# A change to a kernel

A Trainium2 kernel in Tile for eight cores. Each change is traced through the code before it is run; then its result is given, and at the end why.

## The inputs

From the reference program:

~~~python
D_MODEL = 1024
BATCH = 1
SEQ = 256
DEPTH = 2
ATT_HEADS = 8
ATT_KV_HEADS = 2
HEAD_DIM = 64
WINDOW = 128
ATT_BLOCK = 128
ATT_WIDTH = ATT_HEADS * HEAD_DIM
KV_WIDTH = ATT_KV_HEADS * HEAD_DIM
CONV_WIDTH = 512
CONV_K = 3
POOL_SIZES = (2, 4, 8, 16)
POOL_GROUP = 128
POOL_WIDTH = 512
SGU_GROUPS = 4
SGU_CHUNK = 128
SGU_WIDTH = 512
SGU_GROUP = SGU_WIDTH // SGU_GROUPS
N_BRANCH = 4
BRANCH_WIDTH = 512
IN_COLS = ATT_WIDTH + 2 * KV_WIDTH + 3 * CONV_WIDTH + POOL_WIDTH + 2 * SGU_WIDTH + N_BRANCH * D_MODEL
FFN_HIDDEN = 2816
N_EXPERTS = 8
TOP_K = 2
N_DENSE = (DEPTH + 1) // 2
N_MOE = DEPTH // 2
RMS_EPS = 1e-6
NEG_INF = -1e30
kernel_name = "hybrid_gated_multimixer_moe_trunk"
_drawn_inputs = setup_float32
def setup_float32(seed: int = 0) -> dict:
    key = jax.random.key(0)
    ks = jax.random.split(key, 24)
    nrm = lambda k, shape, scale: jax.random.normal(k, shape, jnp.float32) * scale
    gain = lambda k, shape: 1.0 + 0.05 * jax.random.normal(k, shape, jnp.float32)
    return {
        "x": nrm(ks[0], (BATCH, SEQ, D_MODEL), 1.0),
        "ln_mix_g": gain(ks[1], (DEPTH, D_MODEL)),
        "w_in": nrm(ks[2], (DEPTH, D_MODEL, IN_COLS), D_MODEL ** -0.5),
        "attn_sinks": nrm(ks[3], (DEPTH, ATT_HEADS), 1.0),
        "conv_w": nrm(ks[4], (DEPTH, CONV_K, CONV_WIDTH), CONV_K ** -0.5),
        "pool_w": nrm(ks[5], (DEPTH, len(POOL_SIZES), POOL_GROUP, POOL_GROUP), POOL_GROUP ** -0.5),
        "pool_scale": gain(ks[6], (DEPTH, POOL_WIDTH)),
        "sgu_w": nrm(ks[7], (DEPTH, SGU_GROUPS, SGU_CHUNK, SGU_CHUNK), SGU_CHUNK ** -0.5),
        "sgu_b": gain(ks[8], (DEPTH, SGU_GROUPS, SGU_CHUNK)),
        "w_branch": nrm(ks[9], (DEPTH, N_BRANCH, BRANCH_WIDTH, D_MODEL), BRANCH_WIDTH ** -0.5),
        "w_out": nrm(ks[10], (DEPTH, D_MODEL, D_MODEL), D_MODEL ** -0.5),
        "ln_ffn_g": gain(ks[11], (DEPTH, D_MODEL)),
        "dense_w_gate": nrm(ks[12], (N_DENSE, D_MODEL, FFN_HIDDEN), D_MODEL ** -0.5),
        "dense_w_up": nrm(ks[13], (N_DENSE, D_MODEL, FFN_HIDDEN), D_MODEL ** -0.5),
        "dense_w_down": nrm(ks[14], (N_DENSE, FFN_HIDDEN, D_MODEL), FFN_HIDDEN ** -0.5),
        "router_w": nrm(ks[15], (N_MOE, D_MODEL, N_EXPERTS), D_MODEL ** -0.5),
        "router_b": nrm(ks[16], (N_MOE, N_EXPERTS), 0.01),
        "moe_w_gate": nrm(ks[17], (N_MOE, N_EXPERTS, D_MODEL, FFN_HIDDEN), D_MODEL ** -0.5),
        "moe_w_up": nrm(ks[18], (N_MOE, N_EXPERTS, D_MODEL, FFN_HIDDEN), D_MODEL ** -0.5),
        "moe_w_down": nrm(ks[19], (N_MOE, N_EXPERTS, FFN_HIDDEN, D_MODEL), FFN_HIDDEN ** -0.5),
        "ln_final_g": gain(ks[20], (D_MODEL,)),
    }
def setup_float32(seed=0):
    import zlib
    import numpy as np
    out = dict(_drawn_inputs(seed))
    spreads = {}
    factors = {'attn_sinks': 2.871, 'router_b': 6.418}
    for name, (base, spread) in spreads.items():
        noise = np.random.default_rng([zlib.crc32(name.encode()), seed]).standard_normal(out[name].shape)
        drawn = base * np.exp(spread * noise) if base else spread * noise
        out[name] = __import__('jax').numpy.asarray(drawn.astype(out[name].dtype))
    for name, factor in factors.items():
        out[name] = (out[name] * factor).astype(out[name].dtype)
    return out
def setup_inputs():
    return {k: jnp.asarray(v).astype(jnp.bfloat16) for k, v in setup_float32(0).items()}
~~~

## The kernel

This version passes the check below.

~~~python
import ml_dtypes
import numpy as np
import concourse.bass as bass
from concourse import mybir
F32 = mybir.dt.float32
BF = mybir.dt.bfloat16
ALU = mybir.AluOpType
ACTF = mybir.ActivationFunctionType
AX = mybir.AxisListType
D = 1024
S = 256
IN_COLS = 7936
COL_Q, COL_K, COL_V, COL_C, COL_P, COL_U, COL_SV, COL_G = 0, 512, 640, 768, 2304, 2816, 3328, 3840
FH = 352
EH = 2816
NHT = 22
CAP = 96
EPS = 1e-6
ALL = ("core_a", "core_b", "hbm")
PAIR = ("core_a", "core_b")
def input_shard_spec():
    return {
        "attn_sinks": (None, ALL),
        "conv_w": (None, None, ALL),
        "pool_w": (None, PAIR, None, "hbm"),
        "pool_scale": (None, ALL),
        "sgu_w": (None, PAIR, None, None),
        "sgu_b": (None, PAIR, None),
        "w_branch": (None, "hbm", None, PAIR),
        "w_out": (None, None, ALL),
        "ln_ffn_g": (None, ALL),
        "dense_w_gate": (None, None, ALL),
        "dense_w_up": (None, None, ALL),
        "dense_w_down": (None, ALL, None),
        "moe_w_gate": (None, ALL, None, None),
        "moe_w_up": (None, ALL, None, None),
        "moe_w_down": (None, ALL, None, None),
    }
def _tables():
    p = np.arange(128)[:, None]
    f = np.arange(128)[None, :]
    ident = (p == f).astype(np.float32)
    neg = -1e30
    m_prev = np.where(f > p, 0.0, neg)
    m_cur = np.where(f <= p, 0.0, neg)
    amask = np.concatenate([m_cur, m_prev, m_cur], axis=1)
    upper = (p <= f).astype(np.float32)
    strict = (p < f).astype(np.float32)
    tab = np.concatenate([ident, amask, upper, strict], axis=1)
    bands = []
    t = np.arange(256)[None, :]
    s = np.arange(256)[:, None]
    for w in (2, 4, 8, 16):
        cnt = np.minimum(t + 1, w)
        m = ((s <= t) & (s > t - w)) / cnt - (s == t)
        bands.append(np.concatenate([m[:128, :128], m[:128, 128:], m[128:, 128:]], axis=1))
    bands = np.concatenate(bands, axis=1)
    f32 = np.broadcast_to(np.arange(256)[None, :], (128, 256))
    sel = np.concatenate([np.broadcast_to(np.eye(8)[e][None, :], (128, 8)) for e in range(8)], axis=1)
    return (tab.astype(ml_dtypes.bfloat16), bands.astype(ml_dtypes.bfloat16),
            np.ascontiguousarray(f32, dtype=np.float32), np.ascontiguousarray(sel, dtype=np.float32))
def kernel(tc, ins, outs):
    nc = tc.nc
    out = outs[0]
    pe, dve, act, pool_e, sp = nc.tensor, nc.vector, nc.scalar, nc.gpsimd, nc.sync
    pid = sp.partition_id()
    tab_np, bands_np, f32_np, sel_np = _tables()
    tab_d = nc.inline_tensor(tab_np, name="tab_c")
    bands_d = nc.inline_tensor(bands_np, name="bands_c")
    f32_d = nc.inline_tensor(f32_np, name="f32_c")
    sel_d = nc.inline_tensor(sel_np, name="sel_c")
    import contextlib
    es = contextlib.ExitStack()
    ET = mybir.EngineType
    with es:
        cst = es.enter_context(tc.sbuf_pool(name="cst", bufs=1))
        exch = es.enter_context(tc.sbuf_pool(name="exch", bufs=1))
        wts = es.enter_context(tc.sbuf_pool(name="wts", bufs=1))
        wk = es.enter_context(tc.sbuf_pool(name="wk", bufs=1))
        wk2 = es.enter_context(tc.sbuf_pool(name="wk2", bufs=2))
        ps = es.enter_context(tc.psum_pool(name="ps", bufs=1))
        cnt = [0]
        def T(pool, shape, dt=BF, name=None, tag=None, **kw):
            cnt[0] += 1
            nm = f"{name}_{cnt[0]}"
            return pool.tile(shape, dt, name=nm, tag=tag or nm, **kw)
        def mm(dt=F32, shape=None):
            return T(ps, shape or [128, 512], dt, name="mm", tag="mm", bufs=4)
        def sm(dt=F32, shape=None):
            return T(ps, shape or [128, 512], dt, name="sm", tag="sm", bufs=2)
        r_br = T(exch, [128, 8, 256], name="r_br")
        r_mg = T(exch, [128, 2, 8, 256], name="r_mg")
        r_x = T(exch, [128, 8, 256], name="r_x")
        r_st = T(exch, [128, 8, 2], F32, name="r_st")
        r_a2a = T(exch, [128, 8, 256], name="r_a2a")
        r_y = r_mg[:].rearrange("p i r f -> p (i r f)")[:, 0:1024].rearrange("p (r f) -> p r f", r=8)
        r_f = r_br[:]
        AG = dict(repeat="R p f -> S p R f")
        A2A = dict(rearrange="R p S f -> S p R f")
        NSEM = 18
        cc = es.enter_context(tc.collective(replica_groups=[list(range(8))],
                                            shared_outs=[r_br[:], r_mg[:], r_x[:], r_st[:], r_a2a[:]], sems=NSEM))
        nsem = [0]
        es.enter_context(tc.manual_schedule(engines={ET.PE, ET.DVE, ET.Activation, ET.Pool, ET.SP}))
        def send(dst, src, kind):
            sem = cc.sems[nsem[0]]
            nsem[0] += 1
            n = cc.remote_dma_broadcast_einops(dst, src, remote_sem=sem, **kind)
            return sem, n, dst
        def land(tok):
            cc.wait_inc(tok[0], tok[1], acquire=[tok[2]])
        SYNC = mybir.DependencyInfo(mybir.DependencyClass.Sync, mybir.DependencyReason.DATA)
        def load(out_, in_, gate=None):
            i = sp.dma_start(out=out_, in_=in_)
            if gate is not None:
                tc.add_manual_dep(i.ins, gate.ins.name, SYNC, reason="load order")
        def mul(out_, a, b):
            return dve.tensor_tensor(out=out_, in0=a, in1=b, op=ALU.mult)
        XT = 45056 + 19 * 4096
        xin = T(wts, [128, 2, D], name="xin", offset=XT + 4096)
        for b in range(2):
            load(xin[:, b], ins["x"][0, b * 128:b * 128 + 128])
        tab = T(cst, [128, 768], name="tab")
        ident, amask, upper, strict = tab[:, 0:128], tab[:, 128:512], tab[:, 512:640], tab[:, 640:768]
        act.dma_start(out=tab[:], in_=tab_d[:, :])
        gmix = T(cst, [128, 8], name="gmix")
        act.dma_start(out=gmix[:], in_=ins["ln_mix_g"][0].rearrange("(k p) -> p k", p=128),
                      allow_slow_non_contiguous=True)
        ones = T(cst, [128, 128], name="ones")
        dve.memset(ones[:], 1.0)
        onesf = T(cst, [128, 128], F32, name="onesf")
        dve.memset(onesf[:], 1.0)
        identf = T(cst, [128, 128], F32, name="identf")
        W_FFN = 24 * 1024 + 512
        WGU = 22 * 2048
        class MixW:
            pass
        def proj_tiles(w):
            w.w1 = T(wts, [128, 8, 384], name="w1", offset=0)
            w.w2 = T(wts, [128, 8, 256], name="w2", offset=6144)
        def rest_tiles(w):
            w.w3 = T(wts, [128, 8, 2, 256], name="w3", offset=10240)
            w.wb = T(wts, [128, 8, 256], name="wb", offset=18432)
            w.wo = T(wts, [128, 8, 128], name="wo", offset=22528)
        queue = []
        def feed(n, gate=None):
            for _ in range(n):
                queue.pop(0)(gate)
        def load_proj(w, l):
            src = ins["w_in"][l].rearrange("(k p) c -> p k c", p=128)
            def cols(dst, off, n):
                queue.append(lambda gate: load(dst, src[:, :, bass.ds(off, n)], gate))
            cols(w.w1[:, :, 0:64], pid * 64 + COL_Q, 64)
            cols(w.w1[:, :, 128:192], (pid // 4) * 64 + COL_K, 64)
            cols(w.w1[:, :, 64:128], pid * 64 + COL_C, 64)
            cols(w.w1[:, :, 192:256], pid * 64 + (COL_C + 512), 64)
            cols(w.w2[:, :, 0:64], (pid // 4) * 64 + COL_V, 64)
            cols(w.w2[:, :, 64:192], (pid // 2) * 128 + COL_P, 128)
            cols(w.w2[:, :, 192:256], pid * 64 + COL_SV, 64)
            cols(w.w1[:, :, 320:384], pid * 64 + (COL_C + 1024), 64)
            cols(w.w1[:, :, 256:320], pid * 64 + COL_U, 64)
        def load_gates(w, l, j, gate=None):
            src = ins["w_in"][l].rearrange("(k p) c -> p k c", p=128)
            load(w.w3[:, :, j, :],
                 src[:, :, bass.ds((pid % 2) * 2048 + (pid // 2) * 256 + (COL_G + j * 1024), 256)], gate)
        def load_branch(w, l, j, gate=None):
            load(w.wb[64 * j:64 * j + 64], ins["w_branch"][l, j].rearrange("(r p) c -> p r c", p=64), gate)
        def load_out(w, l, gate=None):
            load(w.wo[:], ins["w_out"][l].rearrange("(k p) c -> p k c", p=128), gate)
        mw0 = MixW()
        proj_tiles(mw0)
        rest_tiles(mw0)
        load_proj(mw0, 0)
        feed(9)
        load_gates(mw0, 0, 0)
        load_gates(mw0, 0, 1)
        load_branch(mw0, 0, 0)
        load_branch(mw0, 0, 1)
        load_out(mw0, 0)
        ppid = pool_e.partition_id()
        snk = T(cst, [128, 2], name="snk")
        pool_e.dma_start(out=snk[:], in_=ins["attn_sinks"].rearrange("l h -> h l").broadcast_to([128, 2]),
                         allow_slow_non_contiguous=True)
        convw = T(cst, [128, 2, 3], name="convw")
        pool_e.dma_start(out=convw[64:128], in_=ins["conv_w"].rearrange("l j c -> c l j"),
                         allow_slow_non_contiguous=True)
        sgw = T(cst, [128, 2, 128], name="sgw")
        pool_e.dma_start(out=sgw[:], in_=ins["sgu_w"].rearrange("l g t s -> t (l g) s"))
        sgb = T(cst, [1, 2, 128], name="sgb")
        pool_e.dma_start(out=sgb[:], in_=ins["sgu_b"].rearrange("l g t -> g l t"))
        bands = T(cst, [128, 384], name="bands")
        pool_e.dma_start(out=bands[:], in_=bands_d[:, bass.ds((ppid // 2) * 384, 384)])
        plw = T(cst, [128, 2, 64], name="plw")
        pool_e.dma_start(out=plw[:], in_=ins["pool_w"].rearrange("l g c d -> c (l g) d"))
        pls = T(cst, [64, 2], name="pls")
        pool_e.dma_start(out=pls[:], in_=ins["pool_scale"].rearrange("l c -> c l"), allow_slow_non_contiguous=True)
        xown = T(cst, [128, 2, 128], name="xown")
        gow = T(cst, [128, 4], name="gow")
        sel = T(cst, [128, 8], F32, name="sel")
        rw = T(cst, [128, 8, 8], name="rw")
        rb = T(cst, [128, 8], name="rb")
        gfin = T(cst, [128, 128], name="gfin")
        iota = T(cst, [128, 256], F32, name="iota")
        def late_params(gate):
            load(xown[:], ins["x"][0].rearrange("(b p) d -> p b d", p=128)[:, :, bass.ds(pid * 128, 128)], gate)
            sp.dma_start(out=gow[:, 0:2], in_=ins["ln_ffn_g"].rearrange("l p -> p l"), allow_slow_non_contiguous=True)
            sp.dma_start(out=gow[:, 2:3], in_=ins["ln_mix_g"][1:2].rearrange("l p -> p l")[bass.ds(pid * 128, 128)],
                         allow_slow_non_contiguous=True)
        def router_params(gate):
            load(sel[:], sel_d[:, bass.ds(pid * 8, 8)], gate)
            load(rw[:], ins["router_w"][0].rearrange("(k p) e -> p k e", p=128), gate)
            load(rb[:], ins["router_b"].broadcast_to([128, 8]), gate)
            load(gfin[:], ins["ln_final_g"][None, :][:, bass.ds(pid * 128, 128)].broadcast_to([128, 128]), gate)
            load(iota[:], f32_d[:, :], gate)
        late_params(None)
        negid = T(cst, [128, 128], name="negid")
        iotm = T(cst, [128, 256], F32, name="iotm")
        mhalf = T(cst, [128, 2], F32, name="mhalf")
        pool_e.memset(mhalf[:], -0.5)
        zpad = T(cst, [128, 258], name="zpad")
        pool_e.memset(zpad[:], 0.0)
        scrap = T(ps, [128, 512], F32, name="scrap", tag="scrap")
        def warm(n, after=None):
            for _ in range(n):
                pe.matmul(scrap[:], lhsT=ident, rhs=tab[:, 128:640], start=True, stop=True)
        gmixf = T(cst, [128, 8], F32, name="gmixf")
        dve.tensor_copy(gmixf[:], gmix[:])
        dve.tensor_copy(identf[:], ident)
        ssq = T(cst, [128, 2], F32, name="ssq")
        x0g = T(wts, [128, 8, 256], name="x0g", offset=XT + 8192)
        for b in range(2):
            junk = T(wts, [128, D], name="junk", offset=XT + b * 2048)
            act.activation(junk[:], xin[:, b], ACTF.Square, accum_out=ssq[:, b:b + 1])
        for k in range(0, 8, 2):
            tp = mm(BF, [128, 1024])
            for kk in range(2):
                for b in range(2):
                    pe.transpose(tp[:, kk * 256 + b * 128:kk * 256 + b * 128 + 128],
                                 xin[:, b, (k + kk) * 128:(k + kk + 1) * 128], ident)
            for kk in range(2):
                if kk:
                    act.activation(x0g[:, k + kk], tp[:, kk * 256:kk * 256 + 256], ACTF.Copy,
                                   scale=gmixf[:, k + kk:k + kk + 1])
                else:
                    dve.tensor_scalar(out=x0g[:, k + kk], in0=tp[:, kk * 256:kk * 256 + 256],
                                      scalar1=gmixf[:, k + kk:k + kk + 1], scalar2=None, op0=ALU.mult)
        def make_rstd(ssq_ap, out_=None):
            r = out_ if out_ is not None else T(wk2, [128, 2], F32, name="rstd", tag="rstd")
            dve.tensor_scalar(out=r[:], in0=ssq_ap, scalar1=1.0 / D, scalar2=EPS, op0=ALU.mult, op1=ALU.add)
            pool_e.tensor_tensor(out=r[:], in0=r[:], in1=mhalf[:], op=ALU.pow)
            return r
        def make_rbc(r):
            p = sm()
            for b in range(2):
                dgr = T(wk2, [128, 128], F32, name="dgr", tag="dgr")
                dve.tensor_scalar(out=dgr[:], in0=identf, scalar1=r[:, b:b + 1], scalar2=None, op0=ALU.mult)
                pe.matmul(p[:, b * 128:b * 128 + 128], lhsT=onesf, rhs=dgr[:], start=True, stop=True)
            bc = T(wk2, [128, 256], F32, name="rbc", tag="rbc")
            act.copy(bc[:], p[:, 0:256])
            return bc
        def ssq_landed():
            s_ = T(wk2, [128, 2], F32, name="ssx", tag="ssx")
            dve.tensor_reduce(out=s_[:], in_=r_st[:].rearrange("p r b -> p b r"), axis=AX.X, op=ALU.add)
            return s_
        xres = T(cst, [128, 256], F32, name="xres")
        xresg = T(cst, [128, 256], F32, name="xresg")
        gowf = T(cst, [128, 4], F32, name="gowf")
        hgow = T(cst, [128, 4], F32, name="hgow")
        snkn = T(cst, [128, 2], F32, name="snkn")
        snkf = T(cst, [128, 2], F32, name="snkf")
        plsf = T(cst, [64, 2], F32, name="plsf")
        rbf = T(cst, [128, 8], F32, name="rbf")
        cvf = T(cst, [128, 2, 3], F32, name="cvf")
        diag = []
        wsT = []
        def softmax_consts():
            dve.tensor_copy(snkf[:], snk[:])
            dve.tensor_scalar(out=snkn[:], in0=snk[:], scalar1=-1.0, scalar2=None, op0=ALU.mult)
            dve.tensor_copy(cvf[64:128], convw[64:128])
            for l in range(2):
                dg = T(cst, [128, 3, 64], name="cdiag")
                for j in range(3):
                    pool_e.tensor_scalar(out=dg[64:128, j], in0=tab[64:128, 64:128], scalar1=cvf[64:128, l, j:j + 1],
                                         scalar2=None, op0=ALU.mult)
                diag.append(dg)
        def sgu_consts():
            tp_ = sm(BF, [128, 1024])
            for l in range(2):
                pe.transpose(tp_[:, l * 128:128 + l * 128], sgw[:, l], ident)
            for l in range(2):
                w = T(cst, [128, 128], name="wsT")
                mul(w[:], tp_[:, l * 128:128 + l * 128], upper)
                wsT.append(w)
            dve.tensor_copy(plsf[:], pls[:])
        def residual_consts():
            tp_ = sm(BF, [128, 1024])
            for b in range(2):
                pe.transpose(tp_[:, b * 128:b * 128 + 128], xown[:, b], ident)
            dve.tensor_copy(gowf[:, 0:3], gow[:, 0:3])
            dve.tensor_scalar(out=hgow[:, 0:3], in0=gow[:, 0:3], scalar1=0.5, scalar2=None, op0=ALU.mult)
            dve.tensor_copy(xres[:], tp_[:, 0:256])
            dve.tensor_scalar(out=xresg[:], in0=xres[:], scalar1=gowf[:, 0:1], scalar2=None, op0=ALU.mult)
        def router_consts():
            dve.tensor_copy(rbf[:], rb[:])
            dve.tensor_scalar(out=negid[:], in0=ident, scalar1=-1024.0, scalar2=None, op0=ALU.mult)
            dve.tensor_scalar(out=iotm[:], in0=iota[:], scalar1=-1024.0, scalar2=None, op0=ALU.add)
        def send_stats(sqsrc):
            sq = T(wk, [128, 256], name="sq", tag="sq")
            act.activation(sq[:], sqsrc, ACTF.Square)
            p = sm()
            for b in range(2):
                pe.matmul(p[:, b:b + 1], lhsT=sq[:, b * 128:b * 128 + 128], rhs=ones[:, 0:1], start=True, stop=True)
            st = T(wk, [128, 2], F32, name="st", tag="st")
            gate = dve.tensor_copy(st[:], p[:, 0:2])
            return send(r_st[:], st[:], AG), gate
        def mixer(l, xg, tok, w, first_consts, loads):
            def proj(i):
                p = mm()
                for k in range(8):
                    pe.matmul(p[:, 0:256], lhsT=w.w1[:, k, i * 128:i * 128 + 128], rhs=xg[:, k, :],
                              start=(k == 0), stop=(k == 7))
                return p
            def vproj(b):
                p = mm()
                for k in range(8):
                    pe.matmul(p[:, 0:256], lhsT=xg[:, k, b * 128:b * 128 + 128], rhs=w.w2[:, k, :],
                              start=(k == 0), stop=(k == 7))
                return p
            if tok is None:
                rstd = make_rstd(ssq[:])
                warm(8)
                rbc = make_rbc(rstd)
                softmax_consts()
                p1 = proj(0)
                p2 = proj(1)
            else:
                land(tok[0])
                land(tok[1])
                rstd = make_rstd(ssq_landed()[:])
                p1 = proj(0)
                p2 = proj(1)
                rbc = make_rbc(rstd)
            t1 = T(wk, [128, 256], name="t1", tag="t31")
            t2 = T(wk, [128, 256], name="t2", tag="t32")
            t3 = T(wk, [128, 256], name="t3", tag="t33")
            vps = T(wk, [128, 2, 256], name="vps", tag="vps")
            ybr = T(wk, [128, 4, 2, 256], name="ybr", tag="ybr")
            th = T(wk, [128, 2, 2, 256], name="th", tag="ys")
            gall = T(wk, [128, 2, 2, 256], F32, name="gall", tag="hn")
            mall = T(wk, [128, 2, 2, 256], F32, name="mall", tag="pwT")
            def gates(j):
                p = mm()
                for i in range(2):
                    for k in range(8):
                        pe.matmul(p[:, i * 256:i * 256 + 256], lhsT=w.w3[:, k, j, i * 128:i * 128 + 128],
                                  rhs=xg[:, k, :], start=(k == 0), stop=(k == 7))
                g = gall[:, j]
                for i in range(2):
                    mul(g[:, i], p[:, i * 256:i * 256 + 256], rbc[:])
                act.activation(th[:, j], g, ACTF.Tanh, scale=0.5)
            mul(t1[:], p1[:, 0:256], rbc[:])
            mul(t2[:], p2[:, 0:256], rbc[:])
            pv0 = vproj(0)
            sc = sm()
            pe.matmul(sc[:, 0:384], lhsT=ident, rhs=amask, start=True, stop=False)
            pe.matmul(sc[:, 0:128], lhsT=t1[0:64, 0:128], rhs=t2[0:64, 0:128], start=False, stop=False)
            pe.matmul(sc[:, 128:384], lhsT=t1[0:64, 128:256], rhs=t2[0:64, 0:256], start=False, stop=True)
            act.activation(vps[:, 0], pv0[:, 0:256], ACTF.Copy, scale=rstd[:, 0:1])
            mx = T(wk2, [128, 2], F32, name="mx", tag="mx")
            dve.reduce_max(out=mx[:, 0:1], in_=sc[:, 0:128], axis=AX.X)
            dve.reduce_max(out=mx[:, 1:2], in_=sc[:, 128:384], axis=AX.X)
            nm = T(wk2, [128, 2], F32, name="nm", tag="nm")
            dve.tensor_scalar(out=nm[:], in0=mx[:], scalar1=-0.125, scalar2=snkn[:, l:l + 1], op0=ALU.mult, op1=ALU.min)
            pr = T(wk, [128, 384], name="pr", tag="pr")
            sums = T(wk2, [128, 2], F32, name="sums", tag="sums")
            se = T(wk2, [128, 2], F32, name="se", tag="se")
            act.activation(pr[:, 0:128], sc[:, 0:128], ACTF.Exp, bias=nm[:, 0:1], scale=0.125, accum_out=sums[:, 0:1])
            act.activation(pr[:, 128:384], sc[:, 128:384], ACTF.Exp, bias=nm[:, 1:2], scale=0.125,
                           accum_out=sums[:, 1:2])
            act.activation(se[:], nm[:], ACTF.Exp, bias=snkf[:, l:l + 1], scale=1.0)
            if tok is None:
                sgu_consts()
            p3 = proj(2)
            mul(t3[:], p3[:, 0:256], rbc[:])
            pool_e.tensor_tensor(out=zpad[64:128, 2:258], in0=t2[64:128], in1=t3[64:128], op=ALU.mult)
            pv1 = vproj(1)
            dve.tensor_tensor(out=sums[:], in0=sums[:], in1=se[:], op=ALU.add)
            dve.reciprocal(out=sums[:], in_=sums[:])
            prn = T(wk, [128, 384], name="prn", tag="prn")
            dve.tensor_scalar(out=prn[:, 0:128], in0=pr[:, 0:128], scalar1=sums[:, 0:1], scalar2=None, op0=ALU.mult)
            dve.tensor_scalar(out=prn[:, 128:384], in0=pr[:, 128:384], scalar1=sums[:, 1:2], scalar2=None,
                              op0=ALU.mult)
            act.activation(vps[:, 1], pv1[:, 0:256], ACTF.Copy, scale=rstd[:, 1:2])
            pp = mm()
            pe.matmul(pp[:, 0:128], lhsT=vps[:, 0, 64:192], rhs=bands[:, 0:128], start=True, stop=True)
            pe.matmul(pp[:, 128:256], lhsT=vps[:, 0, 64:192], rhs=bands[:, 128:256], start=True, stop=False)
            pe.matmul(pp[:, 128:256], lhsT=vps[:, 1, 64:192], rhs=bands[:, 256:384], start=False, stop=True)
            pl = T(wk, [128, 256], name="pl", tag="pl")
            act.copy(pl[:], pp[:, 0:256])
            sg = mm()
            for b in range(2):
                pe.matmul(sg[0:64, b * 128:b * 128 + 128], lhsT=vps[:, b, 192:256], rhs=wsT[l][:], start=True,
                          stop=False)
                pe.matmul(sg[0:64, b * 128:b * 128 + 128], lhsT=ones[0:1, 0:64], rhs=sgb[0:1, l], start=False,
                          stop=True)
            tpp = sm(BF, [128, 1024])
            for i in range(3):
                pe.transpose(tpp[:, i * 128:i * 128 + 128], prn[:, i * 128:i * 128 + 128], ident)
            pT = T(wk, [128, 384], name="pT", tag="pT")
            dve.tensor_copy(pT[:], tpp[:, 0:384])
            cp = mm()
            for j in range(3):
                pe.matmul(cp[64:128, 0:256], lhsT=diag[l][64:128, j], rhs=zpad[64:128, j:j + 256],
                          start=(j == 0), stop=(j == 2))
            pq = mm()
            pe.matmul(pq[0:64, 0:256], lhsT=plw[:, l], rhs=pl[:], start=True, stop=True)
            o = sm()
            pe.matmul(o[0:64, 0:128], lhsT=vps[:, 0, 0:64], rhs=pT[:, 0:128], start=True, stop=True)
            pe.matmul(o[0:64, 128:256], lhsT=vps[:, 0, 0:64], rhs=pT[:, 128:256], start=True, stop=False)
            pe.matmul(o[0:64, 128:256], lhsT=vps[:, 1, 0:64], rhs=pT[:, 256:384], start=False, stop=True)
            mul(ybr[64:128, 0, 1], sg[0:64, 0:256], t3[0:64])
            mul(ybr[64:128, 0, 0], cp[64:128, 0:256], t1[64:128])
            act.activation(ybr[0:64, 0, 1], pq[0:64, 0:256], ACTF.Copy, scale=plsf[:, l:l + 1])
            pool_e.tensor_copy(ybr[64:128, 1:4].rearrange("p s n t -> p s (n t)"),
                               ybr[64:128, 0:1].rearrange("p s n t -> p s (n t)").broadcast_to([64, 3, 512]))
            act.copy(ybr[0:64, 0, 0], o[0:64, 0:256])
            last = dve.tensor_copy(ybr[0:64, 1:4].rearrange("p s n t -> p s (n t)"),
                                   ybr[0:64, 0:1].rearrange("p s n t -> p s (n t)").broadcast_to([64, 3, 512]))
            tm = []
            tb = send(r_br[:], ybr[:].rearrange("p s n t -> p (s n) t"), A2A)
            if l == 0:
                proj_tiles(mw1)
                load_proj(mw1, 1)
            feed(loads[0], last)
            for j in range(2):
                gates(j)
            if tok is None:
                residual_consts()
            land(tb)
            for i in range(2):
                ups = [mm(), mm()]
                for r in range(8):
                    for j in range(2):
                        pe.matmul(ups[j][:, 0:256],
                                  lhsT=w.wb[64 * j:64 * j + 64, r, i * 128:i * 128 + 128],
                                  rhs=r_br[64 * j:64 * j + 64, r], start=(r == 0), stop=(r == 7))
                ms = mall[:, i]
                for j in range(2):
                    dve.scalar_tensor_tensor(out=ms[:, j], in0=th[:, j, i], scalar=1.0, in1=ups[j][:, 0:256],
                                             op0=ALU.add, op1=ALU.mult)
                mg = T(wk2, [128, 256], name="mg", tag="mg")
                last = dve.tensor_tensor(out=mg[:], in0=ms[:, 0], in1=ms[:, 1], op=ALU.add)
                tm.append(send(r_mg[:, i], mg[:], AG))
            warm(5)
            feed(loads[1], last)
            p = mm()
            for i in range(2):
                land(tm[i])
                for r in range(8):
                    pe.matmul(p[:, 0:256], lhsT=w.wo[:, 2 * (r // 2) + i], rhs=r_mg[:, i, r],
                              start=(i == 0 and r == 0), stop=(i == 1 and r == 7))
            return p
        def new_x(src, gcol, nextg):
            xs = T(wk, [128, 256], name="xs", tag="xs")
            dve.scalar_tensor_tensor(out=xs[:], in0=src, scalar=hgow[:, gcol:gcol + 1], in1=xresg[:],
                                            op0=ALU.mult, op1=ALU.add)
            tx = send(r_x[:], xs[:], AG)
            dve.scalar_tensor_tensor(out=xres[:], in0=src, scalar=0.5, in1=xres[:], op0=ALU.mult, op1=ALU.add)
            ts, gate = send_stats(xres[:])
            if nextg is not None:
                dve.tensor_scalar(out=xresg[:], in0=xres[:], scalar1=gowf[:, nextg:nextg + 1], scalar2=None,
                                  op0=ALU.mult)
            return xs, tx, ts, gate
        wfg = T(wts, [128, 8, FH], name="wfg", offset=W_FFN)
        wfu = T(wts, [128, 8, FH], name="wfu", offset=W_FFN + 5632)
        wfd = T(wts, [128, 3, D], name="wfd", offset=W_FFN + 11264)
        queue.append(lambda g: load(wfg[:], ins["dense_w_gate"][0].rearrange("(k p) c -> p k c", p=128), g))
        queue.append(lambda g: load(wfu[:], ins["dense_w_up"][0].rearrange("(k p) c -> p k c", p=128), g))
        queue.append(lambda g: load(wfd[:, 0:2], ins["dense_w_down"][0, 0:256].rearrange("(k p) c -> p k c", p=128), g))
        queue.append(lambda g: load(wfd[0:96, 2], ins["dense_w_down"][0, 256:352], g))
        feed(1)
        ORDER = [6, 7, 8, 9, 10, 0, 1, 2, 3, 4, 5]
        wgu, wdn = {}, {}
        def load_gu(c, q):
            t = T(wts, [128, 8, 256], name="wgu", offset=WGU + (c * 2 + q) * 4096)
            wgu[c, q] = t
            src = ins[("moe_w_gate", "moe_w_up")[q]][0, 0].rearrange("(k p) c -> p k c", p=128)
            queue.append(lambda g: load(t[:], src[:, :, c * 256:c * 256 + 256], g))
        def load_dn(c):
            t = T(wts, [128, 2, D], name="wdn", offset=c * 4096)
            wdn[c] = t
            src = ins["moe_w_down"][0, 0, c * 256:c * 256 + 256].rearrange("(k p) c -> p k c", p=128)
            queue.append(lambda g: load(t[:], src, g))
        mw1 = MixW()
        p = mixer(0, x0g, None, mw0, True, (2, 3))
        xs, tx, ts, gate = new_x(p[:, 0:256], 0, 2)
        rest_tiles(mw1)
        feed(7, gate)
        router_params(gate)
        for c in (6, 7):
            for q in range(2):
                load_gu(c, q)
        feed(3, gate)
        land(tx)
        land(ts)
        rstd = make_rstd(ssq_landed()[:])
        act_t = []
        rbc = None
        dacc = [T(ps, [128, 512], F32, name="dacc", tag="y0"), scrap, None, None]
        def ffn_down(h):
            n = 128 if h < 2 else 96
            for j in range(8):
                pe.matmul(dacc[j // 2][:, (j % 2) * 256:(j % 2) * 256 + 256],
                          lhsT=wfd[0:n, h, j * 128:j * 128 + 128], rhs=act_t[h][0:n], start=(h == 0 and j % 2 == 0),
                          stop=(h == 2 and j % 2 == 1))
        for h in range(3):
            n = 128 if h < 2 else 96
            pgu = mm()
            pg, pu = pgu[0:n, 0:256], pgu[0:n, 256:512]
            for dst, wf in ((pg, wfg), (pu, wfu)):
                for k in range(8):
                    pe.matmul(dst, lhsT=wf[:, k, h * 128:h * 128 + n], rhs=r_x[:, k], start=(k == 0), stop=(k == 7))
            if rbc is None:
                rbc = make_rbc(rstd)
            gs = T(wk2, [128, 256], F32, name="gs", tag="gs")
            mul(gs[0:n], pg, rbc[0:n])
            tt = T(wk2, [128, 256], F32, name="tt", tag="mt")
            act.activation(tt[0:n], gs[0:n], ACTF.Tanh, scale=0.5)
            us = T(wk2, [128, 256], F32, name="us", tag="g")
            mul(us[0:n], pu, rbc[0:n])
            dve.scalar_tensor_tensor(out=tt[0:n], in0=tt[0:n], scalar=1.0, in1=gs[0:n], op0=ALU.add, op1=ALU.mult)
            a = T(wk, [128, 256], name="a", tag=f"act{h}")
            mul(a[0:n], tt[0:n], us[0:n])
            act_t.append(a)
        dacc[2:4] = [sm(), sm()]
        for h in range(3):
            ffn_down(h)
        snd = T(wts, [128, 8, 256], name="snd", offset=XT + 4096)
        for j in range(4):
            d_ = snd[:, 2 * j:2 * j + 2].rearrange("p j t -> p (j t)")
            if j % 2:
                gate = act.copy(d_, dacc[j][:])
            else:
                dve.tensor_copy(d_, dacc[j][:])
        ta = send(r_a2a[:], snd[:], A2A)
        warm(5)
        load_gates(mw1, 1, 0, gate)
        land(ta)
        p = mm()
        for r in range(8):
            pe.matmul(p[:, 0:256], lhsT=ident, rhs=r_a2a[:, r], start=(r == 0), stop=(r == 7))
        warm(5)
        xs, tx, ts, gate = new_x(p[:, 0:256], 2, 1)
        load_gates(mw1, 1, 1, gate)
        load_branch(mw1, 1, 0, gate)
        load_branch(mw1, 1, 1, gate)
        load_out(mw1, 1, gate)
        for c in (8, 9, 10):
            for q in range(2):
                load_gu(c, q)
        feed(4, gate)
        router_consts()
        p = mixer(1, r_x, (tx, ts), mw1, False, (2, 1))
        xs, tx, ts, gate = new_x(p[:, 0:256], 1, None)
        load_dn(6)
        load_dn(7)
        for q in range(2):
            load_gu(0, q)
        load_dn(8)
        load_dn(9)
        for c in (1, 2):
            for q in range(2):
                load_gu(c, q)
        load_dn(10)
        load_dn(0)
        for c in (3, 4):
            for q in range(2):
                load_gu(c, q)
        load_dn(1)
        load_dn(2)
        for q in range(2):
            load_gu(5, q)
        for c in (3, 4, 5):
            load_dn(c)
        feed(len(queue), gate)
        xrt = T(wk, [128, 2, 128], F32, name="xrt")
        tpx = sm()
        for b in range(2):
            pe.transpose(tpx[:, b * 128:b * 128 + 128], xres[:, b * 128:b * 128 + 128], identf)
        dve.tensor_copy(xrt[:].rearrange("p b d -> p (b d)"), tpx[:, 0:256])
        land(tx)
        lgp = sm()
        for b in range(2):
            for k in range(8):
                pe.matmul(lgp[:, b * 8:b * 8 + 8], lhsT=r_x[:, k, b * 128:b * 128 + 128], rhs=rw[:, k],
                          start=(k == 0), stop=(k == 7))
        land(ts)
        rstd = T(wk, [128, 2], F32, name="rstdm")
        make_rstd(ssq_landed()[:], rstd)
        hn = T(wk, [128, 2, 8, 128], name="hn")
        for b in range(2):
            tp_ = mm(BF, [128, 1024])
            for k in range(8):
                pe.transpose(tp_[:, k * 128:k * 128 + 128], r_x[:, k, b * 128:b * 128 + 128], ident)
            act.activation(hn[:, b].rearrange("p k d -> p (k d)"), tp_[:], ACTF.Copy, scale=rstd[:, b:b + 1])
        lg = T(wk, [128, 2, 8], F32, name="lg")
        m8 = T(wk, [128, 2, 8], F32, name="m8")
        ix = T(wk, [128, 2, 8], mybir.dt.uint32, name="ix")
        ixf = T(wk, [128, 2, 2], F32, name="ixf")
        msk = T(wk, [128, 2, 8], name="msk")
        oh = T(wk, [128, 2, 8], F32, name="oh")
        cmb = T(wk, [128, 2, 8], F32, name="cmb")
        for b in range(2):
            dve.scalar_tensor_tensor(out=lg[:, b], in0=lgp[:, b * 8:b * 8 + 8], scalar=rstd[:, b:b + 1], in1=rbf[:],
                                     op0=ALU.mult, op1=ALU.add)
        for b in range(2):
            dve.max(out=m8[:, b], in_=lg[:, b])
        for b in range(2):
            dve.max_index(out=ix[:, b], in_max=m8[:, b], in_values=lg[:, b])
        dve.tensor_copy(ixf[:], ix[:, :, 0:2])
        for b in range(2):
            dve.tensor_scalar(out=oh[:, b], in0=iota[:, 0:8], scalar1=ixf[:, b, 0:1], scalar2=None, op0=ALU.is_equal)
        for b in range(2):
            dve.scalar_tensor_tensor(out=msk[:, b], in0=iota[:, 0:8], scalar=ixf[:, b, 1:2], in1=oh[:, b],
                                     op0=ALU.is_equal, op1=ALU.add)
        pos = sm()
        pe.matmul(pos[:, 0:8], lhsT=negid[:], rhs=msk[:, 0], start=True, stop=False)
        pe.matmul(pos[:, 0:8], lhsT=strict, rhs=msk[:, 0], start=False, stop=True)
        pe.matmul(pos[:, 8:16], lhsT=ones[:], rhs=msk[:, 0], start=True, stop=False)
        pe.matmul(pos[:, 8:16], lhsT=negid[:], rhs=msk[:, 1], start=False, stop=False)
        pe.matmul(pos[:, 8:16], lhsT=strict, rhs=msk[:, 1], start=False, stop=True)
        pe.matmul(pos[:, 16:24], lhsT=ones[:], rhs=msk[:, 0], start=True, stop=False)
        pe.matmul(pos[:, 16:24], lhsT=ones[:], rhs=msk[:, 1], start=False, stop=True)
        posw = T(wk, [128, 2, 8], F32, name="posw")
        po = T(wk, [128, 2], F32, name="po")
        for b in range(2):
            dve.scalar_tensor_tensor(out=posw[:, b], in0=pos[:, b * 8:b * 8 + 8], scalar=1.0, in1=sel[:], op0=ALU.mult,
                                     op1=ALU.mult, accum_out=po[:, b:b + 1])
        posm = T(wk, [128, 2, 8], F32, name="posm")
        pb0 = T(wk, [128, 2, CAP], name="pb", tag="pb")
        hg0 = T(wk, [128, 8, CAP], name="hg", tag="hg")
        pwT = T(wk, [128, 2, 8, 128], name="pwT", tag="pwT")
        pws = T(wk, [128, 2, 8, CAP], name="pws", tag="ybr")
        def pick(c0, n, pb):
            for b in range(2):
                dve.tensor_scalar(out=pb[:, b, 0:n], in0=iotm[:, c0:c0 + n], scalar1=po[:, b:b + 1], scalar2=None,
                                  op0=ALU.is_equal)
        def gather_rows(n, pb, hg):
            for k0 in (0, 4):
                q = mm()
                for k in range(4):
                    for b in range(2):
                        pe.matmul(q[:, k * n:k * n + n], lhsT=hn[:, b, k0 + k], rhs=pb[:, b, 0:n], start=(b == 0),
                                  stop=(b == 1))
                dst = hg[:, k0:k0 + 4, 0:n]
                if k0:
                    act.copy(dst, q[:, 0:4 * n].rearrange("p (k n) -> p k n", k=4))
                else:
                    dve.tensor_copy(dst, q[:, 0:4 * n].rearrange("p (k n) -> p k n", k=4))
        def combine_weights():
            dve.tensor_copy(posm[:].rearrange("p b e -> p (b e)"), pos[:, 0:16])
            dm = T(wk, [128, 2], F32, name="dm")
            dve.tensor_tensor(out=dm[:], in0=m8[:, :, 1], in1=m8[:, :, 0], op=ALU.subtract)
            ew = T(wk, [128, 2], F32, name="ew")
            act.activation(ew[:], dm[:], ACTF.Exp)
            w1t = T(wk, [128, 2], F32, name="w1t")
            dve.tensor_scalar(out=w1t[:], in0=ew[:], scalar1=2.0, scalar2=2.0, op0=ALU.mult, op1=ALU.add)
            dve.reciprocal(out=w1t[:], in_=w1t[:])
            mul(ew[:], ew[:], w1t[:])
            for b in range(2):
                dve.tensor_scalar(out=oh[:, b], in0=iota[:, 0:8], scalar1=ixf[:, b, 0:1], scalar2=w1t[:, b:b + 1],
                                  op0=ALU.is_equal, op1=ALU.mult)
                dve.tensor_scalar(out=cmb[:, b], in0=iota[:, 0:8], scalar1=ixf[:, b, 1:2], scalar2=ew[:, b:b + 1],
                                  op0=ALU.is_equal, op1=ALU.mult)
            dve.tensor_tensor(out=cmb[:], in0=cmb[:], in1=oh[:], op=ALU.add)
        def moe_pass(c0, n, hg, ry):
            it = iotm[:, c0:c0 + n]
            y0 = T(ps, [128, 512], F32, name="y0", tag="y0")
            y1 = scrap
            groups = [ORDER[i:i + 2] for i in range(0, 11, 2)]
            def scatter_weights(b):
                for e in range(8):
                    dve.tensor_scalar(out=pws[:, b, e, 0:n], in0=it, scalar1=posm[:, b, e:e + 1],
                                      scalar2=cmb[:, b, e:e + 1], op0=ALU.is_equal, op1=ALU.mult)
            def scatter_t(b):
                tq = sm(BF, [128, 1024])
                for e in range(8):
                    pe.transpose(tq[0:n, e * 128:e * 128 + 128], pws[:, b, e, 0:n], ident)
                act.copy(pwT[0:n, b].rearrange("p e t -> p (e t)"), tq[0:n, :])
            pend = None
            nd = 0
            def down(hts, aa):
                nonlocal nd
                for i, (c, h) in enumerate(hts):
                    for y, o0 in ((y0, 0), (y1, 512)):
                        pe.matmul(y[0:n, :], lhsT=aa[:, i * n:i * n + n], rhs=wdn[c][:, h, o0:o0 + 512],
                                  start=(nd == 0), stop=(nd == NHT - 1))
                    nd += 1
            for gi, grp in enumerate(groups):
                hts = [(c, h) for c in grp for h in range(2)]
                pg, pu = mm(), mm()
                for dst, q in ((pg, 0), (pu, 1)):
                    for i, (c, h) in enumerate(hts):
                        for k in range(8):
                            pe.matmul(dst[:, i * n:i * n + n], lhsT=wgu[c, q][:, k, h * 128:h * 128 + 128],
                                      rhs=hg[:, k, 0:n], start=(k == 0), stop=(k == 7))
                if pend is not None:
                    down(*pend)
                m = len(hts) * n
                tg = T(wk2, [128, 4 * CAP], F32, name="mt", tag="mt")
                act.activation(tg[:, 0:m], pg[:, 0:m], ACTF.Tanh, scale=0.5)
                dve.scalar_tensor_tensor(out=tg[:, 0:m], in0=tg[:, 0:m], scalar=1.0, in1=pg[:, 0:m], op0=ALU.add,
                                         op1=ALU.mult)
                aa = T(wk2, [128, 4 * CAP], name="ma", tag="ma")
                mul(aa[:, 0:m], tg[:, 0:m], pu[:, 0:m])
                pend = (hts, aa)
                if gi in (1, 2):
                    scatter_weights(gi - 1)
                if gi in (2, 3):
                    scatter_t(gi - 2)
            down(*pend)
            ys = T(wk, [128, 8, 128], name="ys", tag="ys")
            act.copy(ys[0:n, 0:4].rearrange("p s d -> p (s d)"), y0[0:n, :])
            dve.tensor_copy(ys[0:n, 4:8].rearrange("p s d -> p (s d)"), y1[0:n, :])
            ty = send(ry[0:n], ys[0:n], A2A)
            land(ty)
            fo = sm()
            for b in range(2):
                for e in range(8):
                    pe.matmul(fo[:, b * 128:b * 128 + 128], lhsT=pwT[0:n, b, e], rhs=ry[0:n, e], start=(e == 0),
                              stop=(e == 7))
            dve.tensor_tensor(out=xrt[:].rearrange("p b d -> p (b d)"), in0=fo[:, 0:256],
                              in1=xrt[:].rearrange("p b d -> p (b d)"), op=ALU.add)
        cmax = T(wk, [128, 1], F32, name="cmax")
        cmaxi = T(wk, [128, 1], mybir.dt.int32, name="cmaxi")
        dve.reduce_max(out=cmax[:], in_=pos[:, 16:24], axis=AX.X)
        dve.tensor_copy(cmaxi[:], cmax[:])
        pick(0, CAP, pb0)
        gather_rows(CAP, pb0, hg0)
        combine_weights()
        cv = nc.values_load(cmaxi[0:1, 0:1])
        with tc.If(cv > CAP):
            for i, c0 in enumerate(range(CAP, S, CAP)):
                n = min(CAP, S - c0)
                pbx = T(wk, [128, 2, CAP], name="pbx", tag="pb")
                pick(c0, n, pbx)
                gather_rows(n, pbx, r_br)
                moe_pass(c0, n, r_br, r_a2a[:].rearrange("p r f -> p (r f)")[:, (i % 2) * 1024:(i % 2) * 1024 + 1024]
                         .rearrange("p (r f) -> p r f", r=8))
        moe_pass(0, CAP, hg0, r_y)
        fst = T(wk, [128, 2], F32, name="fst", tag="st")
        for b in range(2):
            jk = T(wk2, [128, 128], F32, name="jk", tag="g")
            act.activation(jk[:], xrt[:, b], ACTF.Square, accum_out=fst[:, b:b + 1])
        fs = T(wk, [128, 2, 128], name="fs")
        for b in range(2):
            mul(fs[:, b], xrt[:, b], gfin[:])
        ts = send(r_st[:], fst[:], AG)
        tx = send(r_f, fs[:].rearrange("p b d -> p (b d)"), AG)
        land(ts)
        fr = make_rstd(ssq_landed()[:])
        land(tx)
        for b in range(2):
            ob = T(wts, [128, D], name="ob", offset=45056 + b * 2048)
            dve.tensor_scalar(out=ob[:].rearrange("p (r d) -> p r d", r=8), in0=r_f[:, :, b * 128:b * 128 + 128],
                              scalar1=fr[:, b:b + 1], scalar2=None, op0=ALU.mult)
            sp.dma_start(out=out[0, b * 128:b * 128 + 128, :], in_=ob[:])
~~~

## The check

Each version is built for the chip and then run in the instruction-level simulator with its race detector on. The run must end, and the outputs must be finite and agree with the reference within bounds. A version can fail by a data race, a semaphore race, a deadlock, NaN or inf, wrong values, a read of memory that it has not written, or a refusal by the build. The simulator fills memory that was never written with NaN and refuses most reads of bytes that still belong to an earlier tile. Tile gives a tile its slot at its first write; tiles of one tag take their slots in the order in which the code first writes them, while other ready work may be reordered; a deadlock over slots is found when the kernel is built. The race detector takes semaphore waits and drains, with what follows from them, as order. Queue order serves between TensorE's matmuls and transposes, except in the row-tile case below; on another engine it does not order a compute instruction's write after an earlier compute instruction's read, whatever the distance. It also counts as data races, when nothing orders them, two engines on one PSUM bank and 32-partition quadrant, reads included; two matmuls from different row tiles of one tiling mode into one bank and quadrant; and two Pool instructions in which different Q7 cores both read or both write the same 16 partitions, the cores being counted from each operand's start partition. A wait on an engine's compute instruction covers its earlier compute instructions. Most reads of SBUF or PSUM bytes last written under another tensor's name are refused, padding included.

## Change 1, to the kernel above

~~~diff
--- before.py
+++ after.py
@@ -14,7 +14,7 @@
 FH = 352
 EH = 2816
 NHT = 22
-CAP = 96
+CAP = 64
 EPS = 1e-6
 ALL = ("core_a", "core_b", "hbm")
 PAIR = ("core_a", "core_b")
@@ -97,7 +97,7 @@
         r_f = r_br[:]
         AG = dict(repeat="R p f -> S p R f")
         A2A = dict(rearrange="R p S f -> S p R f")
-        NSEM = 18
+        NSEM = 21
         cc = es.enter_context(tc.collective(replica_groups=[list(range(8))],
                                             shared_outs=[r_br[:], r_mg[:], r_x[:], r_st[:], r_a2a[:]], sems=NSEM))
         nsem = [0]
@@ -738,6 +738,26 @@
         pick(0, CAP, pb0)
         gather_rows(CAP, pb0, hg0)
         combine_weights()
+        moe_pass(0, CAP, hg0, r_y)
+        def final_norm():
+            fst = T(wk, [128, 2], F32, name="fst", tag="st")
+            for b in range(2):
+                jk = T(wk2, [128, 128], F32, name="jk", tag="g")
+                act.activation(jk[:], xrt[:, b], ACTF.Square, accum_out=fst[:, b:b + 1])
+            fs = T(wk, [128, 2, 128], name="fs")
+            for b in range(2):
+                mul(fs[:, b], xrt[:, b], gfin[:])
+            ts = send(r_st[:], fst[:], AG)
+            tx = send(r_f, fs[:].rearrange("p b d -> p (b d)"), AG)
+            land(ts)
+            fr = make_rstd(ssq_landed()[:])
+            land(tx)
+            for b in range(2):
+                ob = r_mg[:, 1, 4 * b:4 * b + 4].rearrange("p r f -> p (r f)")
+                dve.tensor_scalar(out=ob.rearrange("p (r d) -> p r d", r=8), in0=r_f[:, :, b * 128:b * 128 + 128],
+                                  scalar1=fr[:, b:b + 1], scalar2=None, op0=ALU.mult)
+                sp.dma_start(out=out[0, b * 128:b * 128 + 128, :], in_=ob)
+        final_norm()
         cv = nc.values_load(cmaxi[0:1, 0:1])
         with tc.If(cv > CAP):
             for i, c0 in enumerate(range(CAP, S, CAP)):
@@ -747,21 +767,4 @@
                 gather_rows(n, pbx, r_br)
                 moe_pass(c0, n, r_br, r_a2a[:].rearrange("p r f -> p (r f)")[:, (i % 2) * 1024:(i % 2) * 1024 + 1024]
                          .rearrange("p (r f) -> p r f", r=8))
-        moe_pass(0, CAP, hg0, r_y)
-        fst = T(wk, [128, 2], F32, name="fst", tag="st")
-        for b in range(2):
-            jk = T(wk2, [128, 128], F32, name="jk", tag="g")
-            act.activation(jk[:], xrt[:, b], ACTF.Square, accum_out=fst[:, b:b + 1])
-        fs = T(wk, [128, 2, 128], name="fs")
-        for b in range(2):
-            mul(fs[:, b], xrt[:, b], gfin[:])
-        ts = send(r_st[:], fst[:], AG)
-        tx = send(r_f, fs[:].rearrange("p b d -> p (b d)"), AG)
-        land(ts)
-        fr = make_rstd(ssq_landed()[:])
-        land(tx)
-        for b in range(2):
-            ob = T(wts, [128, D], name="ob", offset=45056 + b * 2048)
-            dve.tensor_scalar(out=ob[:].rearrange("p (r d) -> p r d", r=8), in0=r_f[:, :, b * 128:b * 128 + 128],
-                              scalar1=fr[:, b:b + 1], scalar2=None, op0=ALU.mult)
-            sp.dma_start(out=out[0, b * 128:b * 128 + 128, :], in_=ob[:])
+            final_norm()
~~~

### Trace

1. The hunks in order.
 - `CAP = 64` alters the shapes of `pb0`, `hg0`, `pws`, `tg`, `aa` and `pbx`, and the range of the overflow loop.
 - `NSEM = 21` enlarges the semaphore list.
 - `moe_pass(0, CAP, hg0, r_y)` moves ahead of `values_load` and the `If`.
 - `final_norm()` wraps the tail, touching `fst` (tag "st"), `jk` (tag "g"), untagged `fs`, `r_st`, `r_f`, which is `r_br`, and `out`. Its `ob` is now `r_mg[:, 1, 4*b:4*b+4]`, not a `wts` tile.
 - The `If` ends with a second `final_norm()`, and the old tail is removed.

2. Overflow trips. `range(64, 256, 64)` gives c0 = 64, 128, 192, each with n = 64. With the main pass, rows 0–255 are covered once. There are 512 picks over 8 experts, a mean of 64. The largest count exceeds 64 unless all are equal, so the `If` is nearly certain to be taken. Is `cv` equal on all cores? It comes from `ones` matmuls over `msk`, built from broadcast `r_x`, broadcast `r_st` and unsplit router weights. The cores take one branch together.

3. Semaphores. Each mixer sends `tb` and two `tm`, so two mixers send 6. Three `new_x` calls send 2 each, making 12, and `ta` makes 13. The main pass gives 14, the first `final_norm` 16, three overflow passes 19, the second `final_norm` 21. The last index is 20 and NSEM is 21. At the old CAP the trips were c0 = 96 and 192, and 13 + 2 + 1 + 2 = 18 agrees. `nsem[0] += 1` gives each send its own semaphore, so no wait can be met by another send.

4. Shapes at n = 64. A full group has 4 × 64 = 256 columns in `pg`, and `gather_rows` fills 4 × 64 = 256 of a bank's 512. Groups in a bank run one after another, so a later `start` clears only finished groups' bits. `y[0:64]` is written and only `y0[0:n]`, `y1[0:n]` are read. `pwT[0:64]` and `ry[0:64]` both start at partition 0, so the `fo` matmuls use one row tile. The old last trip, c0 = 192, also had n = 64. Nothing unwritten is read.

5. Space. `pb` falls from 384 to 256 bytes, `hg` from 1536 to 1024, two `mt` slots from 1536 to 1024 each, and two `ma` slots from 768 to 512 each. The saving is 128 + 512 + 1024 + 512 = 2176 bytes. Tag "ybr" stays at 4096. The second untagged `fs` adds 512. The total shrinks. PSUM stays at 4 + 2 + 1 + 1 banks.

6. Would the first output buffer destroy weights needed later? The old `ob` began at 45056, the start of `wgu[0, 0]`. The new one does not lie there. Flat in `r_mg`, b = 0 takes elements 2048–3071 and b = 1 takes 3072–4095; `r_y` is `[:, 0:1024]`. They are disjoint. No send after mixer 1 targets `r_mg[:, 1]`; its last remote data was acquired by `land(tm[1])` and read by PE matmuls whose result feeds the residual. DVE writes `ob` under the name `r_mg`, and the DMA reads it under that name. Both operands of the `tensor_scalar` are SBUF bf16 from partition 0, with legal shapes `[128, 8, 128]`.

7. Does the main pass, now earlier, overwrite a peer's `r_mg`? Its `r_y` send uses half 0. A peer's last reads there are the `w.wo` matmuls of mixer 1. They precede that peer's `new_x`, whose `tx` this core landed before routing. The send derives from `hn`, hence from that landing.

8. `r_br` after the first `final_norm`. Peers write `r_f` into it, `land(tx)` acquires it, DVE reads it, and then the first trip's `gather_rows(n, pbx, r_br)` writes it with DVE and ACT. The acquire and the reads are recorded accesses of `r_br`, so Tile puts these writes after them. The initial remote `r_f` write is also safe: it depends on `xrt`, so on `land(ty)` from every peer, and each peer's `ys` follows its mixer reads.

9. Can the second `r_f` send hit a peer still reading `r_br` as `hg`? The sender's `fs` depends on trip 3's `fo` and so on the peer's trip-3 `ys`. That `ys` follows the peer's `down` matmuls on PE, and a wait on them covers the earlier gate and up matmuls. The peer's DVE reads of the first `r_f` and `r_st` precede its DVE half of `ys`, so the send's wait covers those too. The second `r_st` write is ordered by the same chain.

10. `r_a2a` halves run 0, 1, 0, a new reuse. Trip 3's send to half 0 follows the sender's trip-2 `fo`, which needed `land(ty)` of trip 2. The peer's trip-2 `ys` follows `down` matmuls issued after its trip-1 `fo`. A wait on those PE instructions covers the trip-1 reads of half 0.

11. Two writes of the same `out` rows: are they ordered? The Trainium skill says two DMAs through the same engine are not ordered, so the SP queue does not close this. The second DVE write of `ob` overwrites `r_mg` bytes that the first output DMA reads, so it must wait for that DMA's completion semaphore. The second DMA waits for that DVE write. The chain orders both DRAM writes row block by row block, even without any tracking of `out`.

12. Values. `xrt` takes the main contribution once and each overflow contribution once before the second normalisation. `xrt` itself is not scaled by `final_norm`, since `jk`, `fst` and `fs` are separate. Scaling the old `r_f` into `ob` changes no residual. The final DMA replaces the partial output. The order of fp32 additions changes only slightly.

13. Slots and moved reads. `posm`, `cmb`, `hn`, `po`, `iotm` and `cmaxi` are single tiles written before the main pass and not renamed, so the `If` still reads live bytes. `pbx` takes `pb0`'s slot after `gather_rows` finished its reads. "st", "g", "ys" and "y0" tiles are each finished before the next of the tag is written, so no circular slot wait appears. `fo` of an earlier pass reads `pwT` before the next `scatter_t` writes it, an ordinary tracked dependency. The removed tail's `land(ts)` and `land(tx)` both recur inside each `final_norm`.

14. Forecast: no fault was found and a pass is expected. The riskiest new access is the second write of `out` through the reused `r_mg` buffer, closed by the second `dve.tensor_scalar(out=ob.rearrange(...` having to wait for the first `sp.dma_start(... in_=ob)`. Next is the third trip's reuse of `r_a2a` half 0, closed by `land(ty)` of the trip before. The remaining doubt is dependency handling across the `If` edge.

Verdict before the run: it passes the check (chance of passing: 82 in 100).

### Result

The version passed the check.

## Why change 1 passed

A near version deadlocked:

~~~text
concourse.bass_interp.DeadlockException: Deadlock detected!
Tile ob_289_1669 (needed by I-1670, InstTensorScalarPtr from kernel.py::757) is waiting for a slot of tag 'ob_289' (without tag= or offset=, a tile's tag is its name) of pool 'wts' (bufs=1); live tiles on the bytes of that tag's free slots: wgu_203_985.
If tiles on the same bytes must be live at the same time, give one of them other bytes, for example with offset= or a larger ring window.
Core 0, ins I-1671, InstDMACopy from kernel.py::759 deadlocked waiting for instruction I-1670, InstTensorScalarPtr from kernel.py::757 to complete in instruction I-1671
[cut]
~~~

From that version to this one:

~~~diff
--- before.py
+++ after.py
@@ -754,8 +754,8 @@
             land(tx)
             for b in range(2):
-                ob = T(wts, [128, D], name="ob", offset=45056 + b * 2048)
-                dve.tensor_scalar(out=ob[:].rearrange("p (r d) -> p r d", r=8), in0=r_f[:, :, b * 128:b * 128 + 128],
+                ob = r_mg[:, 1, 4 * b:4 * b + 4].rearrange("p r f -> p (r f)")
+                dve.tensor_scalar(out=ob.rearrange("p (r d) -> p r d", r=8), in0=r_f[:, :, b * 128:b * 128 + 128],
                                   scalar1=fr[:, b:b + 1], scalar2=None, op0=ALU.mult)
-                sp.dma_start(out=out[0, b * 128:b * 128 + 128, :], in_=ob[:])
+                sp.dma_start(out=out[0, b * 128:b * 128 + 128, :], in_=ob)
         final_norm()
         cv = nc.values_load(cmaxi[0:1, 0:1])
~~~

The likeliest place to break was the output buffer of the first `final_norm()`, which runs before the `If`. Its arm calls `moe_pass` again and reads the `wgu` and `wdn` weights.

The near version put `ob` in `wts` at `offset=45056 + b * 2048`. `WGU` is 22 × 2048 = 45056, so both blocks fall inside `wgu[0, 0]`, 4096 bytes from 45056. The message names `wgu_203_985` as live on those bytes; the only `wgu` tile that lies there is `wgu[0, 0]`, since the next one starts at 49152. Tile frees a tile after all its accessors, and some were in the later arm. The first write of `ob` (I-1670) therefore waited on weights that code after it still had to read, and the output DMA I-1671 waited on I-1670. The rule comes from the message and from Tile's slot handling.

In the kernel before the change the same offset followed the last `moe_pass`, so no reader was left.

Here `ob = r_mg[:, 1, 4 * b:4 * b + 4]` needs no new slot. It takes flat elements 2048–3071 and 3072–4095 of `r_mg`; `r_y` ends at 1023, and no send after mixer 1 targets that half. The second `dve.tensor_scalar` waits for the first output DMA's completion, which orders the two writes of `out`.

On a chip. No chip run of this version is shown, and a pass in the simulator leaves that open.

The trace in hindsight. Step 6 decided it: it saw that the old `ob` began at 45056, "the start of `wgu[0, 0]`", and that the new buffer avoids those bytes. It asked whether weights would be destroyed; the near version shows that Tile instead withholds the slot and the build deadlocks. The recounts agree: 13 + 1 + 2 + 3 + 2 = 21 semaphores, a saving of 2176 bytes, and `r_a2a` halves 0, 1, 0. If the arm was taken, which step 2 shows to be nearly certain, the pass settles, for the simulator, the doubt about dependencies across the `If` edge, the reuse of `r_a2a` half 0 and the repeated writes of `out`.

To carry over. When a step that allocates a tile at a fixed pool offset moves ahead of code that may still run, check whether a tile written earlier on those bytes has a reader later in the program, conditional arms included; if so, and if that reader must itself wait for the new tile's write or for work behind it, its slot cannot be freed in time.
